# A change to a kernel

A Trainium2 kernel in raw Bass. Each change is traced through the code before it is run; then its result is given, and at the end why.

## The inputs

From the reference program:

~~~python
D_MODEL = 2048
BATCH = 1
SEQ = 256
DEPTH = 1
HEAD_DIM = 128
N_HEADS = D_MODEL // HEAD_DIM
N_FOX_HEADS = N_HEADS // 2
N_NSA_HEADS = N_HEADS - N_FOX_HEADS
NSA_GROUP = 4
NSA_KV_HEADS = N_NSA_HEADS // NSA_GROUP
D_MIX = (N_FOX_HEADS + N_NSA_HEADS) * HEAD_DIM
CMP_BLOCK = 32
CMP_STRIDE = 16
SLC_BLOCK = 64
SLC_TOPK = 16
WINDOW = 512
Q_BLOCK = 128
D_FF = -(-8 * D_MODEL // (3 * 256)) * 256
RMS_EPS = 1e-6
NEG_INF = -1e30
FORCE_SCORE = 1e9
FOX_W = N_FOX_HEADS * HEAD_DIM
NSA_W = N_NSA_HEADS * HEAD_DIM
KV_W = NSA_KV_HEADS * HEAD_DIM
IN_SPLITS = (FOX_W, FOX_W, FOX_W, N_FOX_HEADS, NSA_W, KV_W, KV_W, KV_W, KV_W, KV_W, KV_W, 3 * N_NSA_HEADS)
IN_WIDTH = sum(IN_SPLITS)
N_ATTN_HEADS = 8
ATTN_WIDTH = N_ATTN_HEADS * HEAD_DIM
N_CONV_GROUPS = 8
CONV_CH = N_CONV_GROUPS * HEAD_DIM
MIX_WIDTH = ATTN_WIDTH + CONV_CH
IN_COLS = 3 * ATTN_WIDTH + 2 * CONV_CH
CONV_K = 31
MOBA_BLOCK = 256
MOBA_TOPK = 3
Q_CHUNK = 128
N_MOD = 6
LN_EPS = 1e-5
NEG_INF_2 = -1e30
def setup_inputs(seed=0):
    out = dict(first_inputs(seed))
    for name, value in second_inputs(seed + 1).items():
        if name != "x":
            out[name + "_2"] = value
    return out
def setup_inputs(seed=0):
    import zlib
    import numpy as np
    out = dict(_drawn_inputs(seed))
    spreads = {}
    factors = {'attn_norm': 4.545,
     'fox_q_norm': 8.0,
     'fox_k_norm': 8.0,
     'nsa_q_norm': 8.0,
     'cmp_k_norm': 8.0,
     'slc_k_norm': 8.0,
     'win_k_norm': 8.0,
     'cmp_pos_k': 28.553,
     'cmp_pos_v': 7.786,
     'ffn_norm': 3.858,
     'mix_pre_g_2': 8.0,
     'mix_post_g_2': 181.127,
     'conv_b_2': 57.04,
     'conv_ln_g_2': 171.843,
     'conv_ln_b_2': 179.377,
     'ffn_pre_g_2': 182.105,
     'ffn_post_g_2': 200.0}
    for name, (base, spread) in spreads.items():
        noise = np.random.default_rng([zlib.crc32(name.encode()), seed]).standard_normal(out[name].shape)
        drawn = base * np.exp(spread * noise) if base else spread * noise
        out[name] = __import__('jax').numpy.asarray(drawn.astype(out[name].dtype))
    for name, factor in factors.items():
        out[name] = (out[name] * factor).astype(out[name].dtype)
    return out
~~~

## The kernel

This version passes the check below. Parts that the changes do not touch are left out, as marked.

~~~python
def build_two_blocks(nc, io, out):
    import concourse.bass as bass
    from concourse import mybir
    from contextlib import ExitStack
    F32, F32R = mybir.dt.float32, mybir.dt.float32r
    ACT = mybir.ActivationFunctionType
    ALU = mybir.AluOpType
    AX = mybir.AxisListType
    P = 128
    T, D = io["x"].shape[1], io["x"].shape[2]
    TT = T // P
    KD = D // P
    FF = io["w_gate"].shape[2]
    HD = io["fox_q_norm"].shape[1]
    FOX_H = io["fox_forget_bias"].shape[1]
    NSA_H, NSA_G = 8, 2
    HPG = NSA_H // NSA_G
    CW = 512
# ... lines 19 to 23 left out
    CMP_STRIDE, CMP_BLOCK = 16, io["cmp_pos_k"].shape[1]
# ... lines 25 to 27 left out
    BIG = 1e30
# ... lines 29 to 54 left out
    IN1 = [(0, ("normed", "fq", 0)), (CW, ("normed", "fq", 4)), (2 * CW, ("normed", "fk", 0)),
# ... lines 56 to 59 left out
    S_IN1 = []
# ... lines 61 to 65 left out
    SMALL_OUT = 5
# ... lines 67 to 92 left out
    def ffn(tag, dst, ada_list, f):
# ... lines 94 to 98 left out
        for g, n in enumerate(groups):
# ... lines 100 to 127 left out
            while j < n:
# ... lines 129 to 132 left out
                if trips > 1:
                    body, _ = pair(j, trips, nxt)
                    steps.append(dict(loop=trips, body=body))
                else:
                    body, _ = pair(j, 1, nxt)
# ... lines 138 to 194 left out
    def note(steps, last):
        for s in steps:
            for trip in range(s.get("loop", 1)):
                for c in s.get("body", [s]):
                    p = c["prev"]
                    C = c["C"] + 2 * trip
# ... lines 201 to 209 left out
    READ, n_free = {}, [0, 0]
# ... lines 211 to 217 left out
    JOBS = []
    for h in range(FOX_H):
        JOBS.append(dict(q="fq", k="fk", v="fv", h=h, kv=h, o=h, chunk=h, first=True, last=True, gate=None,
                         table="mask", decay=True, cmp=False))
# ... lines 222 to 227 left out
        JOBS.append(dict(q="mq", k="mk", v="mv", h=h, kv=h, o=N_OUT_1 + h, chunk=h, first=True, last=True,
                         gate=None, table="mask2", decay=False, cmp=False))
    top = ExitStack()
    with top:
        def sb(name, shape, dt=F32, scope=None, side=None):
            kw = {"side": side} if side else {}
            return (scope or top).enter_context(nc.sbuf_tensor(name, shape, dt, **kw))
        def sem(name):
            return top.enter_context(nc.semaphore(name))
# ... lines 237 to 242 left out
        ysb = sb("ysb", [P, TT, CW])
        zsb = sb("zsb", [P, TT, CW])
        ident = sb("ident", [P, P])
# ... lines 246 to 294 left out
        A = ExitStack()
        heads = {n: sb(n, [P, k, T], F32, A) for n, k in
                 (("fq", FOX_H), ("fk", FOX_H), ("nq", NSA_H), ("kc", NSA_G), ("vc", NSA_G), ("ks", NSA_G),
                  ("kw", NSA_G))}
        vals = {n: sb(n, [P, TT, k, HD], F32, A) for n, k in (("fv", FOX_H), ("vs", NSA_G), ("vw", NSA_G))}
# ... lines 300 to 314 stand in the diff
        kc_ss = sb("kc_ss", [64, 3], F32, A)
        kcmpT = sb("kcmpT", [P, 64], F32, A)
        vcmp = sb("vcmp", [P, NSA_G, HD], F32, A)
        cmp_min = sb("cmp_min", [P, TT * NSA_H], F32, A)
        cmp_sum = sb("cmp_sum", [P, TT * NSA_H], F32, A)
        row_min1 = sb("row_min1", [P, 2, TT], F32, A)
        row_sum1 = sb("row_sum1", [P, 2, TT], F32, A)
        row_inv1 = sb("row_inv1", [P, 2, TT], F32, A)
        A.close()
# ... lines 324 to 346 left out
        bank = [top.enter_context(nc.psum_tensor(f"bank{i}", [P, CW], F32)) for i in range(8)]
# ... lines 348 to 350 left out
        MISC = [bank[6], bank[7]]
        raw_loaded = [sem(f"raw_loaded{i}") for i in range(RAW_SLOTS)]
        hi_done, lo_done, parts_used = sem("hi_done"), sem("lo_done"), sem("parts_used")
        acc_free = [sem("acc_free0"), sem("acc_free1")]
        params_loaded, small_loaded = sem("params_loaded"), sem("small_loaded")
        x_loaded = [sem(f"x_loaded{t}") for t in range(TT)]
        tables_made = sem("tables_made")
        cols_turned, cols_ready = sem("cols_turned"), sem("cols_ready")
        c_ready = sem("c_ready")
        ss_act, ms_ready, std_ready, rstd_ready = (sem("ss_act"), sem("ms_ready"), sem("std_ready"),
                                                   sem("rstd_ready"))
        xn_ready_a, xn_ready_d, xn_turned, full_ready = (sem("xn_ready_a"), sem("xn_ready_d"), sem("xn_turned"),
                                                         sem("full_ready"))
        y_gated, small_folded = sem("y_gated"), sem("small_folded")
        act_hi_done, act_lo_done = sem("act_hi_done"), sem("act_lo_done")
        ws_split_hi, ws_split, small_mm, small_out = (sem("ws_split_hi"), sem("ws_split"), sem("small_mm"),
                                                      sem("small_out"))
        head_sq, head_std_ready = sem("head_sq"), sem("head_std_ready")
        turned, turn_out_a, turn_out_d = sem("turned"), sem("turn_out_a"), sem("turn_out_d")
        glu_sig, glu_ready = sem("glu_sig"), sem("glu_ready")
        sig_ready, h_ready, h_turned = sem("sig_ready"), sem("h_ready"), sem("h_turned")
        mid_hi_done, mid_lo_done = sem("mid_hi_done"), sem("mid_lo_done")
        ada_loaded = [sem("ada_loaded0"), sem("ada_loaded1")]
        ada_bias_loaded, ada_used, ada_summed, ada_out = (sem("ada_bias_loaded"), sem("ada_used"),
                                                          sem("ada_summed"), sem("ada_out"))
        gate_loaded = sem("gate_loaded")
# ... lines 377 to 383 stand in the diff
        scored, reduced, exped, scaled, p_turned, p_out, pv_done = (
            sem("scored"), sem("reduced"), sem("exped"), sem("scaled"), sem("p_turned"), sem("p_out"),
            sem("pv_done"))
        o_hi, o_lo = sem("o_hi"), sem("o_lo")
        uT_zero, conv_pool, conv_dve = sem("uT_zero"), sem("conv_pool"), sem("conv_dve")
        ln_sum, ln_d, ln_sq, ln_var, ln_std, ln_y, ln_silu, ln_hi, ln_lo = (
            sem("ln_sum"), sem("ln_d"), sem("ln_sq"), sem("ln_var"), sem("ln_std"), sem("ln_y"), sem("ln_silu"),
            sem("ln_hi"), sem("ln_lo"))
        x_updated, out_stored = sem("x_updated"), sem("out_stored")
        chain_d, chain_a, chain_p = sem("chain_d"), sem("chain_a"), sem("chain_p")
        READ_SEM = {"gate": sig_ready, "up": h_ready, "glu": glu_sig, ("free", 0): acc_free[0],
                    ("free", 1): acc_free[1]}
        def wait_read(eng, C, r=None):
            key, value = READ[C]
            eng.wait_ge(READ_SEM[key], at(value, r, 2))
# ... lines 399 to 410 left out
        def keep(eng, prev, t, put, done):
# ... lines 412 to 422 left out
            elif kind == "plain":
                g = -SCALE if prev[1] == "mq" else 1.0
                put(heads[prev[1]][:, prev[2]:prev[2] + HPC, cols_t], v(0, 4), g).then_inc(done, 1)
            else:
                k = HPC if kind == "normed" else NSA_G
# ... lines 428 to 433 stand in the diff
            for s in steps:
                if "loop" in s:
                    with eng.Fori(0, s["loop"]) as r:
                        for c in s["body"]:
                            do(c, r)
# ... lines 439 to 441 left out
        def _(sp):
# ... lines 443 to 460 left out
            def ada_load(c, r, i):
                a = c["ada"]
                unit = a["A"] + i
# ... lines 464 to 469 left out
                if a["half"] == 0 and i == 0:
                    if unit < 2:
                        sp.wait_ge(tables_made, 2)
                    sp.dma_start(ada_bias[0:1, :], io["ada_b_2"][0:1, bass.ds(n0, CW)]).then_inc(ada_bias_loaded, 16)
            def load(c, r):
                for u in range(c["nu"]):
# ... lines 476 to 479 left out
                    if R == 0:
                        sp.dma_start(w_small[:, :, 0:FOX_H], W["w_in"][:, :, o_ff:o_ff + FOX_H]).then_inc(small_loaded, 16)
                        sp.dma_start(w_small[:, :, FOX_H:N_SMALL], W["w_in"][:, :, o_gt:o_gt + 3 * NSA_H]).then_inc(
# ... lines 483 to 486 left out
                    ada_at = ADA_LATE if c is S_OUT2[0] else ADA_AT
# ... lines 488 to 491 left out
            run(S_IN1, sp, load)
# ... lines 493 to 499 left out
            c0 = S_OUT1[0]
            for u in range(RAW_SLOTS):
                slot_free(c0["R"] + u, None, 0)
                sp.dma_start(raw[:, (c0["R"] + u) % RAW_SLOTS],
                             W["w_out"][:, KPU * u:KPU * u + KPU, 0:CW]).then_inc(
                    raw_loaded[(c0["R"] + u) % RAW_SLOTS], 16)
            def load_out1(c, r):
                if c is c0:
# ... lines 508 to 537 left out
        def _(pool):
            n = [0]
            def link(ins):
                n[0] += 1
                ins.then_inc(chain_p, 1)
                pool.wait_ge(chain_p, n[0])
            for i, val in enumerate((1e-6, 1e-5, 1.0, 0.0)):
                link(pool.memset(consts[:, i:i + 1], val))
            link(pool.memset(ident[:, :], 0.0))
            link(pool.affine_select(out=ident[:, :], in_=ident[:, :], pattern=[[-1, P]],
                                    compare_op=ALU.not_equal, fill=1.0, base=0, channel_multiplier=1))
# ... lines 549 to 556 stand in the diff
            link(pool.iota(dist[:, :], pattern=[[-1, T]], base=P, channel_multiplier=1,
                           allow_small_or_imprecise_dtypes=True))
            for h in range(NSA_H):
                slope = 2.0 ** (-8.0 * (h + 1) / NSA_H)
                link(pool.tensor_scalar(alibi[:, h, :], dist[:, :], slope, None, ALU.mult))
                link(pool.tensor_tensor(alibi[:, h, :], alibi[:, h, :], mask[:, :], ALU.add))
            pat = [[P, TT], [0, NSA_H], [-CMP_STRIDE, 32]]
            base = -(CMP_BLOCK - 1)
            link(pool.iota(cmp_tab[:, :, :, :], pattern=pat, base=base, channel_multiplier=1,
                           allow_small_or_imprecise_dtypes=True))
            for h in range(NSA_H):
                slope = 2.0 ** (-8.0 * (h + 1) / NSA_H)
                link(pool.tensor_scalar(cmp_tab[:, :, h, :], cmp_tab[:, :, h, :], slope, None, ALU.mult))
            link(pool.affine_select(out=cmp_tab[:, :, :, :], in_=cmp_tab[:, :, :, :], pattern=pat,
                                    compare_op=ALU.is_ge, fill=BIG, base=base, channel_multiplier=1))
            pool.memset(ada_bias[:, :], 0.0)
            link(pool.memset(cmp_ok[:, :, :], 1.0))
            link(pool.affine_select(out=cmp_ok[:, :, :], in_=cmp_ok[:, :, :], pattern=[pat[0], pat[2]],
                                    compare_op=ALU.is_ge, fill=0.0, base=base, channel_multiplier=1))
            pool.memset(vcmp[:, :, :], 0.0).then_inc(tables_made, 1)
# ... lines 577 to 582 left out
            link(pool.affine_select(out=mask2[:, :], in_=mask2[:, :], pattern=[[-1, T]], compare_op=ALU.is_ge,
                                    fill=BIG, base=P, channel_multiplier=1))
# ... lines 585 to 588 left out
            for k in range(CONV_K):
                for g in CONV_POOL:
# ... lines 591 to 593 left out
                    if k == 0:
                        ins = pool.tensor_scalar(convT[:, g, t0:], src, wk, cols[:, 86 + g:87 + g], ALU.mult, ALU.add)
                        link(ins)
                    else:
                        link(pool.tensor_scalar(conv_tmp[:, 0, t0:], src, wk, None, ALU.mult))
# ... lines 599 to 604 left out
        def _(pe):
            pe.wait_ge(tables_made, 1)
            pe.wait_ge(params_loaded, 16 * N_PARAM)
            pe.transpose(MISC[0][:, 0:110], rows0[0:110, :], ident[0:110, 0:110])
            pe.transpose(MISC[0][:, 128:192], rows1[:, :], ident[0:64, 0:64])
            for g in range(CONV_G):
                ins = pe.transpose(MISC[1][:, 32 * g:32 * g + CONV_K], conv_rows[:, g * P:(g + 1) * P],
                                   ident[0:CONV_K, 0:CONV_K])
# ... lines 613 to 645 left out
            def small_fold():
                pe.wait_ge(small_folded, 1)
                for t in range(TT):
                    for part in range(2):
                        ins = pe.matmul(MISC[0][:, t * N_SMALL:(t + 1) * N_SMALL],
                                        ysb[0:2 * N_SMALL, 0, t * P:(t + 1) * P],
                                        ident[0:2 * N_SMALL, part * N_SMALL:(part + 1) * N_SMALL],
                                        start=(part == 0), stop=(part == 1))
                ins.then_inc(small_mm, 1)
            def consume(prev, C, r):
                if prev is None or prev[0] in ("value", "keep_a", "add", "gate"):
                    return
                if prev[0] == "up":
# ... lines 659 to 662 left out
                    for t in range(TT):
                        for c in range(HPC):
                            ins = pe.transpose(TURN[t][:, c * P:(c + 1) * P], zsb[:, t, c * P:(c + 1) * P], ident[:, :])
# ... lines 666 to 676 left out
                for t in range(TT):
                    for c in range(k):
                        ins = pe.transpose(TURN[t][:, c * P:(c + 1) * P], ysb[:, t, c * P:(c + 1) * P], ident[:, :])
                ins.then_inc(turned, 1)
            def gemm(c, r, before=lambda u: None, after=lambda u: None):
# ... lines 682 to 684 left out
                for u in range(nu):
# ... lines 686 to 706 left out
                            ins = pe.matmul(A_[t][:, :], l_, w_hi[:, s, kk, :], start=False,
                                            stop=(k == KPU * nu - 1))
                    ins.then_inc(parts_used, 1)
                    after(u)
                    if u == min(4, nu - 3):
# ... lines 712 to 724 stand in the diff
                        if a["blk"] >= 1:
                            pe.wait_ge(ada_out, at(a["blk"], r, 1))
                        if a["kind"] == "col":
                            for j in range(4):
                                ins = pe.matmul(MISC[0][:, j:j + 1], ada_acc[:, j * P:(j + 1) * P], ones[:, 0:1],
                                                start=True, stop=True)
                        else:
                            ins = pe.matmul(MISC[0][:, :], ones[:, :], ada_acc[:, :], start=True, stop=True)
                        ins.then_inc(ada_summed, 1)
            def attend(j0, j1, cost, prob, probT, hook=lambda i: None):
                def scores(j):
                    b, s = JOBS[j], bank[j % 2]
                    if j - j0 >= 2:
                        pe.wait_ge(reduced, 2 * (j - 1))
                    q, k = heads[b["q"]], heads[b["k"]]
                    for t, c0, n in ((0, 0, P), (1, P, T)):
                        ins = pe.matmul(s[:, c0:c0 + n], q[:, b["h"], t * P:(t + 1) * P], k[:, b["kv"], 0:n],
# ... lines 742 to 751 stand in the diff
                    if j - j0 >= 2:
                        pe.wait_ge(p_out, j - 1)
                    for c in range(3):
                        ins = pe.transpose(bank[2 + j % 2][:, c * P:(c + 1) * P], prob[:, j % 2, c * P:(c + 1) * P],
                                           ident[:, :])
                    ins.then_inc(p_turned, 1)
                def values(j):
                    b = JOBS[j]
                    o = bank[4 + b["o"] % 2]
                    pe.wait_ge(p_out, j + 1)
                    if b["first"] and j > j0 and b["o"] - JOBS[j0]["o"] >= 2:
# ... lines 763 to 773 left out
                for i in range(j0, j1 + 3):
                    if i < j1:
                        scores(i)
                    if j0 + 2 <= i < j1 + 2:
                        turn(i - 2)
                    if i >= j0 + 3:
                        values(i - 3)
                    hook(i)
            first_gemm(S_IN1[0], 0)
            run(S_IN1[1:], pe, gemm)
# ... lines 784 to 790 stand in the diff
                if i in (-1, 0):
                    kind, blk = i + 1, (blk_k, blk_v)[i + 1]
                    pe.wait_ge(blk_zero, kind + 1)
                    pe.wait_ge(blk_ready, kind + 1)
                    for j in range(4):
                        R = R_CMP + 4 * kind + j
                        pe.wait_ge(raw_loaded[R % RAW_SLOTS], 16 * (R // RAW_SLOTS + 1))
                        w = raw[:, R % RAW_SLOTS].rearrange("p a n -> p (a n)")
                        for l in range(8):
                            ins = pe.matmul(MISC[kind][0:64, 0:HD], blk[:, 8 * j + l, :], w[:, l * HD:(l + 1) * HD],
                                            start=(j + l == 0), stop=(j == 3 and l == 7))
                        ins.then_inc(cmp_used, 1)
                if i == 1:
                    pe.wait_ge(kc_n, 1)
                    pe.transpose(MISC[0][:, T:T + 64], kcn[:, :], ident[0:64, 0:64]).then_inc(kc_turned, 1)
                if i == 3:
                    pe.wait_ge(kc_ready, 1)
                    pe.wait_ge(vc_ready, 1)
                    for h in range(NSA_H):
                        for t in range(TT):
                            g = h // HPG
                            c0 = (t * NSA_H + h) * 32
                            ins = pe.matmul(MISC[1][:, c0:c0 + 32], heads["nq"][:, h, t * P:(t + 1) * P],
                                            kcmpT[:, 32 * g:32 * g + 32], start=True, stop=True)
                    ins.then_inc(cmp_scored, 1)
                if i == 8:
                    pe.wait_ge(cmp_p, 1)
                    for hh in range(2):
                        for t in range(TT):
                            src = cmp_prob[:, t * NSA_H + hh * 4:t * NSA_H + hh * 4 + 4, :].rearrange(
                                "p h n -> p (h n)")
                            ins = pe.transpose(MISC[0][:, (hh * TT + t) * P:(hh * TT + t + 1) * P], src, ident[:, :])
# ... lines 823 to 835 left out
            def layer_norm(i):
                if i == N_JOB1 + 2:
                    pe.wait_ge(conv_pool, 1)
                    pe.wait_ge(conv_dve, len(early) + len(late))
                    for g in range(CONV_G):
                        ins = pe.matmul(MISC[0][:, 0:T], ones[:, :], convT[:, g, :], start=(g == 0),
                                        stop=(g == CONV_G - 1))
                    ins.then_inc(ln_sum, 1)
                if i == N_JOB1 + 5:
                    pe.wait_ge(ln_sq, 1)
                    for g in range(CONV_G):
                        ins = pe.matmul(MISC[1][:, 0:T], ones[:, :], conv_sq[:, g, :], start=(g == 0),
# ... lines 848 to 854 left out
        def _(act):
            chain = [0]
            def link(ins):
                chain[0] += 1
                ins.then_inc(chain_a, 1)
                act.wait_ge(chain_a, chain[0])
            n_sq = [0]
            def square(i, t, q, src):
                act.activation(ysb[:, 0, :], src, ACT.Square, accum_out=sq_sum[:, i, t, q:q + 1]).then_inc(ss_act, 1)
# ... lines 864 to 895 left out
            def pre(prev, C, r):
# ... lines 897 to 900 left out
                if kind == "gate":
# ... lines 902 to 904 left out
                    for t in range(TT):
                        ins = act.activation(ysb[:, t, :], A_[t][:, :], ACT.Silu).then_inc(sig_ready, 1)
                elif kind == "add" and prev[4] is not None:
                    _, dst, n, how, i = prev
# ... lines 909 to 931 left out
                elif kind == "plain":
                    i = TURNS.index(prev)
                    if i >= 1:
                        act.wait_ge(turned, i)
# ... lines 936 to 953 left out
            def post(prev, C, r):
# ... lines 955 to 966 left out
                act.wait_ge(turned, i + 1)
                keep(act, prev, 0, lambda o, s, g: act.activation(o, s, ACT.Copy, scale=g), turn_out_a)
            def split(c, r, before=lambda u: None, units=None):
                for u in units or range(c["nu"]):
# ... lines 971 to 982 left out
                    if c is S_IN1[SMALL_OUT + 1] and u == 6:
                        act.wait_ge(lf_d, 1)
                        link(act.activation(lf[:, 2], lf[:, 1], ACT.Exp, scale=-1.0))
                        act.activation(lf[:, 3], lf[:, 2], ACT.Ln, bias=consts[:, 2:3]).then_inc(lf_a, 1)
                        act.activation(gate_e[:, :, :], small[:, :, FOX_H:], ACT.Exp, scale=-1.0).then_inc(gate_exp, 1)
# ... lines 988 to 1014 left out
            act.wait_ge(tables_made, 1)
# ... lines 1016 to 1094 left out
        def _(dve):
            chain = [0]
            def link(ins):
                chain[0] += 1
                ins.then_inc(chain_d, 1)
                dve.wait_ge(chain_d, chain[0])
# ... lines 1101 to 1106 left out
            def rows(i, i_stat):
# ... lines 1108 to 1110 left out
                dve.tensor_scalar(ysb[:, i % 2, KPU * P:2 * KPU * P], x_res[:, 1, j * KPU * P:(j + 1) * KPU * P],
                                  rstd[:, i_stat, 1:2], None, ALU.mult).then_inc(xn_ready_d, 1)
            def first_split(c, n, i_stat):
# ... lines 1114 to 1130 left out
                def after(u):
                    low(n * NU + u, u)
                    if n == 0 and u == 1:
                        dve.wait_ge(ws_split_hi, 1)
                        dve.tensor_tensor(ws[:, :, 1, :], w_small[:, :, :], ws[:, :, 0, :].bitcast(F32),
                                          ALU.subtract).then_inc(ws_split, 1)
# ... lines 1137 to 1139 left out
            def low(i, j):
                dve.wait_ge(full_ready, i + 1)
                dve.wait_ge(act_hi_done, i + 1)
                dve.tensor_tensor(act_lo[:, KPU * j:KPU * j + KPU, :].rearrange("p k t -> p (k t)"), zsb[:, i % 2, :],
                                  act_hi[:, KPU * j:KPU * j + KPU, :].bitcast(F32).rearrange("p k t -> p (k t)"),
                                  ALU.subtract).then_inc(act_lo_done, 1)
            def pre(prev, C, r):
# ... lines 1147 to 1150 left out
                if kind == "up":
# ... lines 1152 to 1155 left out
                    for t in range(TT):
                        dve.tensor_tensor(zsb[:, t, :], A_[t][:, :], ysb[:, t, :], ALU.mult).then_inc(h_ready, 1)
                    return
                if kind == "add":
                    _, dst, n, how, i = prev
# ... lines 1161 to 1173 left out
                    if how == "gated_sum":
                        for t in range(TT):
                            dve.wait_ge(ss_act, squares(i) + TT * n + t + 1)
                            o = d[:, t, cols_n]
                            dve.tensor_tensor(o, o, gate_row2[:, cols_n], ALU.mult).then_inc(y_gated, 1)
                    return
                if kind in ("normed", "kv"):
# ... lines 1181 to 1185 left out
                    if i >= 1:
                        dve.wait_ge(turned, i)
# ... lines 1188 to 1194 left out
                elif kind == "glu":
                    i = TURNS.index(prev)
                    dve.wait_ge(turned, i)
                    for t in range(TT):
                        dve.wait_ge(glu_sig, 2 * prev[1] + t + 1)
                        dve.tensor_tensor(ysb[:, t, :], zsb[:, t, :], a_keep[:, t, :], ALU.mult).then_inc(glu_ready, 1)
            def post(prev, C, r):
                if prev is None or prev[0] in ("value", "keep_a", "add", "gate"):
                    return
                if prev[0] == "up":
                    q = prev[1]
                    k0 = at(prev[2], r, 4)
                    for t in range(TT):
                        dve.wait_ge(mid_hi_done, at(2 * q + t + 1, r, 2))
                        dve.tensor_tensor(mid_lo[:, bass.ds(k0, 4), t * P:(t + 1) * P],
                                          TURN[t][:, :].rearrange("p (k t) -> p k t", t=P),
                                          mid_hi[:, bass.ds(k0, 4), t * P:(t + 1) * P].bitcast(F32),
                                          ALU.subtract).then_inc(mid_lo_done, 1)
                    return
                dve.wait_ge(turned, TURNS.index(prev) + 1)
# ... lines 1215 to 1231 left out
            def ada_step(c, r, i):
# ... lines 1233 to 1235 left out
                for kk in range(KPU):
# ... lines 1237 to 1239 left out
                    if k == 0:
# ... lines 1241 to 1243 left out
                        ins = dve.scalar_tensor_tensor(ada_acc[:, :], w, cc, ada_bias[:, :], ALU.mult, ALU.add)
                    else:
                        dve.wait_ge(ada_used, at(2 * unit + kk, r, 16))
                        ins = dve.scalar_tensor_tensor(ada_acc[:, :], w, cc, ada_acc[:, :], ALU.mult, ALU.add)
                    ins.then_inc(ada_used, 1)
            def ada_keep(a, r):
                dve.wait_ge(ada_summed, at(a["blk"] + 1, r, 1))
                if a["kind"] == "col":
                    j0 = a["dst"]
                    dve.tensor_copy(mod_cols[:, bass.ds(at(j0, r, 4), 4)], MISC[0][:, 0:4]).then_inc(ada_out, 1)
                else:
                    row = gate_row1 if a["kind"] == "row" else gate_row2
                    o = row[:, bass.ds(at(a["dst"], r, CW), CW)]
                    dve.tensor_tensor(o, MISC[0][:, :], o, ALU.mult).then_inc(ada_out, 1)
            def split(c, r, before=lambda u: None, after=lambda u: None, units=None):
                nu = c["nu"]
                conv = list(c.get("conv", []))
                for u in units or range(nu):
# ... lines 1262 to 1266 left out
                    dve.tensor_tensor(w_lo[:, U % SPLIT_SLOTS].rearrange("p k n -> p (k n)"),
                                      raw[:, R % RAW_SLOTS].rearrange("p k n -> p (k n)"),
                                      w_hi[:, U % SPLIT_SLOTS].bitcast(F32).rearrange("p k n -> p (k n)"),
                                      ALU.subtract).then_inc(lo_done, 1)
                    after(u)
                    for _ in range(-(-len(conv) // (nu - u))):
# ... lines 1273 to 1276 left out
                    if u == 2 and c is S_OUT1[2]:
# ... lines 1278 to 1280 left out
                    if c is S_IN1[SMALL_OUT + 1] and u == 3:
                        dve.wait_ge(small_mm, 2)
                        dve.tensor_copy(small[:, :, :].rearrange("p t n -> p (t n)"),
                                        MISC[0][:, 0:TT * N_SMALL]).then_inc(small_out, 1)
                    if u == 3:
                        pre(c["prev"], c["C"], r)
                    if c is S_IN1[SMALL_OUT] and u == 3:
                        dve.wait_ge(small_mm, 1)
                        dve.tensor_copy(ysb[0:2 * N_SMALL, 0, 0:T], MISC[0][0:2 * N_SMALL, 0:T]).then_inc(
                            small_folded, 1)
                    if c is S_IN1[SMALL_OUT + 1] and u == 3:
                        dve.wait_ge(small_out, 1)
                        link(dve.tensor_tensor(lf[:, 0], small[:, :, 0:FOX_H],
                                               forget_bias[:, :].unsqueeze(1).to_broadcast([P, TT, FOX_H]), ALU.add))
                        dve.scalar_tensor_tensor(lf[:, 1], lf[:, 0], -1.0, lf[:, 0], ALU.mult, ALU.max).then_inc(lf_d, 1)
# ... lines 1296 to 1309 stand in the diff
                    ada_step(c, r, 3)
                post(c["prev"], c["C"], r)
# ... lines 1312 to 1317 stand in the diff
                        b = JOBS[i]
                        tab = {"mask": lambda: mask[:, :], "mask2": lambda: mask2[:, :],
                               "alibi": lambda: alibi[:, b["h"], :]}[b["table"]]()
                        dve.wait_ge(scored, i + 1)
                        if i - j0 >= 2:
                            dve.wait_ge(exped, 2 * (i - 1))
                        for t, c0, n in ((0, 0, P), (1, P, T)):
# ... lines 1325 to 1330 stand in the diff
                        dve.wait_ge(exped, 2 * j + 2)
                        link(dve.reciprocal(row_inv[:, j % 2, :], row_sum[:, j % 2, :]))
                        if b["gate"] is not None:
                            link(dve.tensor_tensor(row_inv[:, j % 2, :], row_inv[:, j % 2, :],
                                                   gates[:, :, b["gate"]], ALU.mult))
                        for t, c0, n in ((0, 0, P), (1, P, T)):
                            dve.tensor_scalar(prob[:, j % 2, c0:c0 + n], prob[:, j % 2, c0:c0 + n],
                                              row_inv[:, j % 2, t:t + 1], None, ALU.mult).then_inc(scaled, 1)
                    if i >= j0 + 4 and JOBS[i - 4]["last"]:
                        b = JOBS[i - 4]
                        dve.wait_ge(o_hi, b["o"] + 1)
                        dve.tensor_tensor(mid_lo[:, b["chunk"], :], bank[4 + b["o"] % 2][:, 0:T],
                                          mid_hi[:, b["chunk"], :].bitcast(F32), ALU.subtract).then_inc(o_lo, 1)
                    hook(i)
            def gated_add(i_stat, base):
                for t in range(TT):
                    for q in range(D // CW):
                        cols_q = slice(q * CW, (q + 1) * CW)
                        dve.scalar_tensor_tensor(x_res[:, t, cols_q], y_acc[:, t, cols_q], rstd[:, i_stat, t:t + 1],
                                                 x_res[:, t, cols_q], ALU.mult, ALU.add).then_inc(x_updated, 1)
                dve.wait_ge(x_updated, base + TT * (D // CW))
            dve.wait_ge(x_loaded[1], 16)
            for q in range(D // CW):
                x_q = x_res[:, 1, q * CW:(q + 1) * CW]
                link(dve.tensor_tensor_reduce(zsb[:, 1, :], x_q, x_q, 1.0, 0.0, ALU.mult, ALU.add,
# ... lines 1356 to 1359 left out
            dve.tensor_copy(cols[:, 0:110], MISC[0][:, 0:110]).then_inc(cols_ready, 1)
            dve.tensor_copy(pos_cols[:, :], MISC[0][:, 128:192])
            dve.tensor_copy(conv_w_cols[:, :, 0:CONV_K],
                            MISC[1][:, 0:32 * CONV_G].rearrange("p (g k) -> p g k", k=32)[:, :, 0:CONV_K]).then_inc(
                cols_ready, 1)
            dve.wait_ge(cols_ready, 2)
            dve.tensor_scalar(q_gain[:, 0:1], cols[:, 80:81], -SCALE, None, ALU.mult)
            dve.tensor_scalar(q_gain[:, 1:2], cols[:, 82:83], -SCALE, None, ALU.mult)
            link(dve.tensor_copy(norm_scale[:, 0:2, :].rearrange("p n k -> p (n k)"), cols[:, 0:2 * KD]))
            dve.wait_ge(tables_made, 1)
            first_split(S_IN1[0], 0, 0)
            run(S_IN1[1:], dve, split)
            dve.wait_ge(parts_used, U_CMP)
            dve.wait_ge(gates_ready, 1)
            def compressed(i):
                if i in (-2, -1):
                    kind, blk, src = ((0, blk_k, "kc"), (1, blk_v, "vc"))[i + 2]
                    for g in range(NSA_G):
                        for j in range(2):
# ... lines 1379 to 1381 left out
                            ins = dve.tensor_tensor(blk[:, 16 * j:16 * j + 16, 32 * g:32 * g + N_CMP], tok,
                                                    pc.unsqueeze(2).to_broadcast([P, 16, N_CMP]), ALU.add)
                    ins.then_inc(blk_ready, 1)
                early_split(S_OUT1[0], i, N_JOB1)
                if i == 0:
                    dve.wait_ge(kc_std, 1)
                    link(dve.reciprocal(kc_ss[:, 2:3], kc_ss[:, 1:2]))
                    dve.tensor_scalar(kcn[:, :], MISC[0][0:64, 0:HD], kc_ss[:, 2:3], None, ALU.mult).then_inc(kc_n, 1)
                if i == 2:
                    dve.wait_ge(cmp_used, 8)
                    dve.wait_ge(tables_made, 2)
                    for q in range(4):
                        for g in range(NSA_G):
                            ins = dve.tensor_copy(vcmp[32 * q:32 * q + 16, g, :], MISC[1][32 * g:32 * g + 16, 0:HD])
                    ins.then_inc(vc_ready, 1)
                    dve.wait_ge(kc_turned, 1)
                    dve.tensor_scalar(kcmpT[:, :], MISC[0][:, T:T + 64], cols[:, 83:84], None, ALU.mult).then_inc(
                        kc_ready, 1)
                if i == 4:
                    dve.wait_ge(cmp_scored, 1)
                    link(dve.tensor_tensor(cmp_cost[:, :, :].rearrange("p h n -> p (h n)"), MISC[1][:, :],
                                           cmp_tab[:, :, :, :].rearrange("p t h n -> p (t h n)"), ALU.add))
                    link(dve.tensor_reduce(cmp_min[:, :], cmp_cost[:, :, :], AX.X, ALU.min))
                    dve.tensor_tensor(cmp_cost[:, :, :], cmp_cost[:, :, :],
                                      cmp_min[:, :].unsqueeze(2).to_broadcast([P, TT * NSA_H, 32]),
                                      ALU.subtract).then_inc(cmp_shift, 1)
                if i == 6:
                    dve.wait_ge(cmp_exp, 1)
                    probs4 = cmp_prob[:, :, :].rearrange("p (t h) n -> p t h n", t=TT)
                    link(dve.tensor_tensor(probs4, probs4,
                                           cmp_ok[:, :, :].unsqueeze(2).to_broadcast([P, TT, NSA_H, 32]), ALU.mult))
                    link(dve.tensor_reduce(cmp_sum[:, :], cmp_prob[:, :, :], AX.X, ALU.add))
                    link(dve.tensor_scalar(cmp_sum[:, :], cmp_sum[:, :], 1e-30, None, ALU.max))
                    link(dve.reciprocal(cmp_min[:, :], cmp_sum[:, :]))
                    link(dve.tensor_tensor(cmp_min[:, :].rearrange("p (t h) -> p t h", t=TT),
                                           cmp_min[:, :].rearrange("p (t h) -> p t h", t=TT),
                                           gates[:, :, :].rearrange("p t (h b) -> p t h b", b=3)[:, :, :, 0], ALU.mult))
# ... lines 1419 to 1424 stand in the diff
            dve.wait_ge(c_ready, 1)
            split(S_OUT1[0], None, units=range(EARLY, NU))
            run(S_OUT1[1:], dve, split)
            def last_add(prev, C, U, kept=None):
                dve.wait_ge(parts_used, U)
# ... lines 1430 to 1441 left out
            for i in range(2):
                sh, sc = 2 * i * KD, (2 * i + 1) * KD
                dve.tensor_copy(norm_shift[:, 2 + i, :], mod_cols[:, sh:sh + KD])
                link(dve.scalar_tensor_tensor(norm_scale[:, 2 + i, :], mod_cols[:, sc:sc + KD], 1.0,
                                              cols[:, (2 + i) * KD:(3 + i) * KD], ALU.add, ALU.mult))
# ... lines 1447 to 1452 left out
            def layer_norm(i):
                if i == N_JOB1 + 3:
                    dve.wait_ge(ln_sum, 1)
                    link(dve.tensor_scalar(conv_mu[:, :], MISC[0][:, 0:T], 1.0 / CONV_CH, None, ALU.mult))
                    dve.tensor_tensor(convT[:, :, :], convT[:, :, :],
                                      conv_mu[:, :].unsqueeze(1).to_broadcast([P, CONV_G, T]),
                                      ALU.subtract).then_inc(ln_d, 1)
                early_split(S_OUT2[0], i, len(JOBS))
                if i == len(JOBS) + 1:
                    dve.wait_ge(ln_std, 1)
                    dve.reciprocal(conv_rs[:, :], conv_rs[:, :]).then_inc(ln_d, 1)
                if i == len(JOBS) + 3:
                    dve.wait_ge(ln_d, 2)
                    for half in range(2):
                        part = convT[:, half * CONV_G // 2:(half + 1) * CONV_G // 2, :]
                        dve.tensor_tensor(part, part, conv_rs[:, :].unsqueeze(1).to_broadcast([P, CONV_G // 2, T]),
                                          ALU.mult).then_inc(ln_y, 1)
            def conv_lo(u):
                if u in (EARLY + 1, EARLY + 3):
# ... lines 1472 to 1474 left out
                    dve.tensor_tensor(mid_lo[:, CONV_G + k0:CONV_G + k1, :], convT[:, k0:k1, :],
                                      mid_hi[:, CONV_G + k0:CONV_G + k1, :].bitcast(F32), ALU.subtract).then_inc(
                        ln_lo, 1)
            attend(N_JOB1, len(JOBS), cost2, prob2, row_min2, row_sum2, row_inv2, layer_norm)
# ... lines 1479 to 1496 left out
def kernel(**inputs):
# ... lines 1498 to 1503 left out
    for name in INPUTS:
        a = np.ascontiguousarray(inputs[name])
        arrays[f"in_{name}"] = a
        io[name] = nc.dram_tensor(f"in_{name}", a.shape, mybir.dt.from_np(a.dtype), kind="ExternalInput").ap()
# ... lines 1508 to 1512 left out
~~~

## The check

Each version is built for the chip and then run in the instruction-level simulator with its race detector on. The run must end, and the outputs must be finite and agree with the reference within bounds. A version can fail by a data race, a semaphore race, a deadlock, NaN or inf, wrong values, a read of memory that it has not written, or a refusal by the build. The simulator fills memory that was never written with NaN and refuses most reads of bytes that still belong to an earlier tile.

## Change 1, to the kernel above

~~~diff
--- before.py
+++ after.py
@@ -300,15 +300,14 @@
         ws = sb("ws", [P, KD, 2, N_SMALL], F32R, A)
         small = sb("small", [P, TT, N_SMALL], F32, A)
         forget_bias = sb("forget_bias", [P, FOX_H], F32, A)
-        upper = sb("upper", [P, T], F32, A)
+        upper = sb("upper", [P, P], F32, A)
+        after_key = sb("after_key", [P, T], F32, A)
         mask = sb("mask", [P, T], F32, A)
         dist = sb("dist", [P, T], F32, A)
         alibi = sb("alibi", [P, NSA_H, T], F32, A)
         cmp_tab = sb("cmp_tab", [P, TT, NSA_H, 32], F32, A)
         cmp_ok = sb("cmp_ok", [P, TT, 32], F32, A)
         lf = sb("lf", [P, 6, TT, FOX_H], F32, A)
-        decay = sb("decay", [FOX_H, T], F32, A)
-        minus_eye = sb("minus_eye", [FOX_H, FOX_H], F32, A)
         gates = sb("gates", [P, TT, 3 * NSA_H], F32, A)
         gate_e = sb("gate_e", [P, TT, 3 * NSA_H], F32, A)
         kcn = sb("kcn", [64, HD], F32, A)
@@ -377,7 +376,7 @@
         blk_zero, blk_ready, cmp_used = sem("blk_zero"), sem("blk_ready"), sem("cmp_used")
         kc_std, kc_n, kc_turned, kc_ready, vc_ready = (sem("kc_std"), sem("kc_n"), sem("kc_turned"),
                                                        sem("kc_ready"), sem("vc_ready"))
-        lf_a, lf_d, lf_cum, decay_ready = sem("lf_a"), sem("lf_d"), sem("lf_cum"), sem("decay_ready")
+        lf_a, lf_d, span_ready = sem("lf_a"), sem("lf_d"), sem("span_ready")
         gate_exp, gates_ready = sem("gate_exp"), sem("gates_ready")
         cmp_scored, cmp_shift, cmp_exp, cmp_p, cmp_pT, cmp_pT_out = (
             sem("cmp_scored"), sem("cmp_shift"), sem("cmp_exp"), sem("cmp_p"), sem("cmp_pT"), sem("cmp_pT_out"))
@@ -428,6 +427,8 @@
                 gain = {"fq": q_gain[:, 0:1], "fk": cols[:, 81:82], "nq": q_gain[:, 1:2],
                         "ks": cols[:, 84:85], "kw": cols[:, 85:86]}[prev[1]]
                 put(heads[prev[1]][:, prev[2]:prev[2] + k, cols_t], v(0, k), gain).then_inc(done, 1)
+        def span_of(j):
+            return ysb[:, j % 2, 0:T].rearrange("p (t q) -> p t q", q=P)
         def squares(i):
             return i * TT * (D // CW) - (D // CW if i else 0)
         def run(steps, eng, do):
@@ -549,8 +550,11 @@
             link(pool.memset(ones[:, :], 1.0))
             pool.memset(norm_shift[:, 0:2, :], 0.0).then_inc(tables_made, 1)
             link(pool.memset(upper[:, :], 1.0))
-            link(pool.affine_select(out=upper[:, :], in_=upper[:, :], pattern=[[1, T]], compare_op=ALU.is_ge,
+            link(pool.affine_select(out=upper[:, :], in_=upper[:, :], pattern=[[1, P]], compare_op=ALU.is_ge,
                                     fill=0.0, base=0, channel_multiplier=-1))
+            link(pool.memset(after_key[:, :], 1.0))
+            link(pool.affine_select(out=after_key[:, P:T], in_=after_key[:, P:T], pattern=[[-1, P]],
+                                    compare_op=ALU.is_ge, fill=0.0, base=-1, channel_multiplier=1))
             link(pool.memset(mask[:, :], 0.0))
             link(pool.affine_select(out=mask[:, :], in_=mask[:, :], pattern=[[-1, T]], compare_op=ALU.is_ge,
                                     fill=BIG, base=P, channel_multiplier=1))
@@ -712,13 +716,6 @@
                         consume(c["prev"], C, r)
                     if c is S_IN1[SMALL_OUT] and u == 6:
                         small_fold()
-                    if c is S_IN1[SMALL_OUT + 2] and u == 3:
-                        pe.wait_ge(lf_d, 2)
-                        pe.wait_ge(tables_made, 2)
-                        o = MISC[0][0:FOX_H, 0:T]
-                        pe.matmul(o, lf[:, 5, 0, :], upper[:, :], start=True, stop=False)
-                        pe.matmul(MISC[0][0:FOX_H, P:T], lf[:, 5, 1, :], upper[:, 0:P], start=False,
-                                  stop=True).then_inc(lf_cum, 1)
                     a = c["ada"]
                     if a and a["half"] == 1 and u == 5:
                         pe.wait_ge(ada_used, at(2 * (a["A"] + 4), r, 16))
@@ -742,10 +739,12 @@
                                         start=True, stop=not b["decay"])
                         if b["decay"]:
                             h = b["h"]
-                            pe.matmul(s[:, c0:c0 + n], decay[:, t * P:(t + 1) * P],
-                                      minus_eye[:, h:h + 1].to_broadcast([FOX_H, n]), start=False, stop=False)
-                            ins = pe.matmul(s[:, c0:c0 + n], ident[0:FOX_H, h:h + 1].to_broadcast([FOX_H, P]),
-                                            decay[:, 0:n], start=False, stop=True)
+                            pe.wait_ge(span_ready, j + 1)
+                            if t == 1:
+                                pe.matmul(s[:, c0:c0 + P], lf[:, 5, 0, h:h + 1].to_broadcast([P, P]),
+                                          after_key[:, P:T], start=False, stop=False)
+                            ins = pe.matmul(s[:, c0:c0 + n], span_of(j)[:, t, :], after_key[:, T - n:T], start=False,
+                                            stop=True)
                     ins.then_inc(scored, 1)
                 def turn(j):
                     pe.wait_ge(scaled, 2 * j + 2)
@@ -784,7 +783,6 @@
             consume(LAST1, C_IN1, None)
             wait_read(pe, C_IN1 - 2)
             wait_read(pe, C_IN1 - 1)
-            pe.wait_ge(decay_ready, 1)
             pe.wait_ge(turn_out_a, len(IN1) - 2)
             pe.wait_ge(turn_out_d, len(IN1) - 2)
             def compressed(i):
@@ -1296,14 +1294,10 @@
                         link(dve.tensor_scalar(lf[:, 4], lf[:, 0], 0.0, None, ALU.min))
                     if c is S_IN1[SMALL_OUT + 2] and u == 1:
                         dve.wait_ge(lf_a, 1)
-                        dve.tensor_tensor(lf[:, 5], lf[:, 4], lf[:, 3], ALU.subtract).then_inc(lf_d, 1)
+                        dve.tensor_tensor(lf[:, 5], lf[:, 3], lf[:, 4], ALU.subtract).then_inc(lf_d, 1)
                         dve.wait_ge(gate_exp, 1)
                         link(dve.tensor_scalar(gate_e[:, :, :], gate_e[:, :, :], 1.0, None, ALU.add))
                         dve.reciprocal(gates[:, :, :], gate_e[:, :, :]).then_inc(gates_ready, 1)
-                        dve.tensor_scalar(minus_eye[:, :], ident[0:FOX_H, 0:FOX_H], -1.0, None, ALU.mult)
-                    if c is S_IN1[SMALL_OUT + 2] and u == 6:
-                        dve.wait_ge(lf_cum, 1)
-                        dve.tensor_copy(decay[:, :], MISC[0][0:FOX_H, 0:T]).then_inc(decay_ready, 1)
                 if u < nu - 1:
                     return
                 if c["ada"] and nu < 7:
@@ -1312,6 +1306,11 @@
             def early_split(c, i, j1):
                 if j1 - 2 <= i < j1 - 2 + EARLY:
                     split(c, None, units=[i - (j1 - 2)])
+            def spans(j):
+                h = JOBS[j]["h"]
+                for t in range(TT):
+                    ins = dve.tensor_scalar(span_of(j)[:, t, :], upper[:, :], lf[:, 5, t, h:h + 1], None, ALU.mult)
+                ins.then_inc(span_ready, 1)
             def attend(j0, j1, cost, prob, row_min, row_sum, row_inv, hook=lambda i: None):
                 for i in range(j0, j1 + 4):
                     if i < j1:
@@ -1325,6 +1324,8 @@
                             dve.tensor_tensor_reduce(cost[:, i % 2, c0:c0 + n], bank[i % 2][:, c0:c0 + n],
                                                      tab[:, T - n:T], 1.0, 3.0e38, ALU.add, ALU.min,
                                                      row_min[:, i % 2, t:t + 1]).then_inc(reduced, 1)
+                        if i + 2 < j1 and JOBS[i + 2]["decay"]:
+                            spans(i + 2)
                     if j0 < i <= j1:
                         j = i - 1
                         b = JOBS[j]
@@ -1419,6 +1420,10 @@
                     dve.tensor_tensor(cmp_prob[:, :, :], cmp_prob[:, :, :],
                                       cmp_min[:, :].unsqueeze(2).to_broadcast([P, TT * NSA_H, 32]),
                                       ALU.mult).then_inc(cmp_p, 1)
+            dve.wait_ge(lf_d, 2)
+            dve.wait_ge(turned, len([c for _, c in IN1 if c[0] != "value"]))
+            spans(0)
+            spans(1)
             compressed(-2)
             compressed(-1)
             attend(0, N_JOB1, cost1, prob1, row_min1, row_sum1, row_inv1, compressed)
~~~

### Trace

1. The hunks in diff order.
 - Allocation: `upper` shrinks to [P,P], `after_key` [P,T] is new, and `decay` and `minus_eye` go.
 - Semaphores: `lf_cum` and `decay_ready` go, `span_ready` is new.
 - `span_of(j)` is a view of `ysb[:, j % 2, 0:T]` as [P,2,P].
 - Pool: `upper` is selected over P columns. `after_key` is filled with ones, then selected in columns P:T.
 - PE gemm: the cumulative matmuls into MISC[0] go, with `pe.wait_ge(lf_d, 2)` and `pe.wait_ge(tables_made, 2)`.
 - PE `scores`: `span_ready` wait, one half-width matmul at t=1, and one span matmul per t.
 - PE: `decay_ready` wait goes.
 - DVE split: the sign of `lf[:, 5]` flips; `minus_eye`, the `lf_cum` wait and the `decay` copy go.
 - DVE: `spans(j)` is added, called inside `attend` for i+2.
 - DVE: before `compressed(-2)`, waits on `lf_d` and `turned`, then `spans(0)` and `spans(1)`.

2. Space. Per partition: `upper` -512 B, `after_key` +1024 B, `decay` -1024 B, `minus_eye` -32 B, so the total shrinks by 544 B. Later tensors in scope A move. Buffers allocated after `A.close()` may overlap different A tensors than before, but their lines are left out.

3. Are the values right? The old `lf[:, 5]` was min(x,0) - ln(1+e^-|x|), the log sigmoid, and the cost added -D_q + D_k. The new `lf[:, 5]` is its negative, so the cost must add the sum of it over k < m <= q. `upper[m,q]` keeps 1 where q-m >= 0. `after_key[m,P+k]` keeps 1 where -1+m-k >= 0, so m > k. At t=0, `after_key[:, 128:256]` gives k < m <= q inside block 0. At t=1, n=256: columns 0:128 are ones, and every m <= q of block 1 counts for a block 0 key; columns 128:256 give the block 1 keys. The half-width matmul adds, for any query of block 1, the block 0 positions m > k, into s[:,128:256]. All terms are present, once each.

4. Accumulation flags. For decay jobs the q·k matmul has start=True, stop=False. At t=1 it covers columns 128:384; the middle one adds to 128:256 with start=False; the last covers 128:384 with stop=True. The t=0 group is complete before the t=1 start clears the bank's bits, and per the Trainium skill's PSUM page only bits are cleared, not data. Width is 384 of 512 fp32. The values survive.

5. Operands. The [P,1] column `lf[:, 5, 0, h:h+1]` broadcast to [P,P] as a stationary operand is the same form as the removed `ident[...]` broadcast. `span_of(j)[:, t, :]` is a contiguous [128,128] slice. The scalar in `spans` is a [P,1] fp32 operand. All begin at partition 0. Legal.

6. `span_ready` counts. Does every `scores(j)` find j+1? `spans(0)` and `spans(1)` give 2. DVE at i=0 gives 3, at i=3 gives 6, at i=5 gives 8 for job 7. At i=6 `JOBS[8]["decay"]` is false, because the 8 fox jobs come first. PE at j=2 needs `reduced` 2, from DVE i=0, then `span_ready` 3, issued right after it. At j=7 it needs 8. DVE at i=5 needs `scored` 6 and `exped` 8. There is no cycle.

7. Slot reuse. `spans(2)` overwrites slot 0, read by `scores(0)`. DVE has passed `dve.wait_ge(scored, 1)` at i=0, and `scored` rides on the last matmul; matmuls complete in program order. At i=5, `spans(7)` overwrites span 5 after `scored` 6. Closed.

8. First use of `ysb`. Could PE still be transposing from it? The wait is `turned` >= the number of non-value entries of IN1. The PE gate `turn_out_a, len(IN1) - 2` agrees with two value entries. PE issues the last of those transposes inside the input gemms, without depending on the spans. That wait closes the read of the old contents. Whether ACT uses `ysb` as scratch for the compressed-key squares lies in left-out lines. After attention, ACT's squares come behind `scored` and `reduced`, so that side is ordered.

9. `lf[:, 5]` reaches DVE by `dve.wait_ge(lf_d, 2)`, with increments at `lf[:, 1]` and `lf[:, 5]`. PE reads `lf[:, 5, 0]` after `span_ready` 1. Both ordered.

10. Who orders `upper` for DVE? Previously only PE read it, after `pe.wait_ge(tables_made, 2)`. Pool signals `tables_made` 1 on the `norm_shift` memset, and writes `upper` after that. The second increment is on the `vcmp` memset, after `upper`, `after_key` and `mask`. `spans(0)` reads `upper` on DVE. The printed DVE waits before it are `tables_made` 1, `parts_used`, `gates_ready`, `lf_d` 2 and `turned`. The `dve.wait_ge(tables_made, 2)` stands in `compressed` at i == 2, after `spans(0)` through `spans(3)` have been issued.

11. Could the order come indirectly? `lf_d` and `gates_ready` are DVE's own, fed by ACT, whose printed wait is `tables_made` 1. `turned` comes from PE, whose printed wait is now also `tables_made` 1; the wait for 2 left with the removed block. SP waits for `tables_made` 2 only for the first ada units. DVE's `c_ready` wait before `S_OUT1` places the ada work after this attention. `chain_p` is waited on by Pool alone. No printed edge connects Pool's `upper` write to the DVE read.

12. The other tables. DVE at i=0 reads `mask`, formerly ordered through PE's wait and then `lf_cum` or `scored`. PE reads `after_key` in `scores(0)`. PE's `blk_zero` wait in `compressed(-1)` may supply an edge if Pool makes that increment after the tables and the call precedes `attend`; those lines are left out. Such an edge comes too late for `spans(0)`, which waits only for `turned`.

13. Removed `decay_ready` and `lf_cum`: they guarded MISC[0] for the cumulative result, which no longer exists. DVE's `small` copy from MISC[0] completes before `lf[:, 0]` through `small_out`. PE's next MISC[0] write, kind 0 of the compressed keys, waits for `blk_ready`, a later DVE event. Closed.

14. Weighing. Arithmetic, flags, slots and counts hold. The forecast fault is DVE's read of `upper` in `spans(0)`, with no path from Pool's second `tables_made` increment; `mask` and possibly `after_key` lose their order from the same removed wait. Pool has likely finished in time, so values would look right, but the race detector should report it. The remaining doubt is an unseen wait for `tables_made` 2 on ACT, PE or DVE during the input gemms.

Verdict before the run: it fails with a data race (chance of passing: 30 in 100).

### Result

The version failed with a data race.

~~~text
RaceCondition: Single-core race (core 0)
READ(upper) without proper synchronization with prior op WRITE(upper) which is Pool instruction #15, but this READ is only synchronized with Pool instructions through #13.
Prior Instruction I-2398 :  PL TensorScalarAffineSelect wait:S[chain_p]>=8 out=[dt.float32@upper_set:[[128, 128], [1, 128]]] in=[R[Pool_zero], dt.float32@upper_set:[[128, 128], [1, 128]]] base=0 pattern=[[1, 128]] channel_multiplier=-1 compare_op=AluOpType.is_ge fill_value=nan  update:S[chain_p]++1
Current Instruction I-16753 : DVE TensorScalarPtr wait:S[turned]>=9 out=[dt.float32@ysb_set:[[1024, 128], [1, 128]]] in=[dt.float32@upper_set:[[128, 128], [1, 128]], dt.float32@lf_set+80:[[96, 128], [1, 1]]] op0=AluOpType.mult reverse0=False op1=AluOpType.bypass reverse1=False apply_transpose=False is_tensor_scalar_addr=False is_scalar_tensor_tensor=False is_tensor_tensor_scan=False negate_second_output=False 
~~~

## Trying a fix

Step 10 found this: the read of `upper` by `spans(0)` on DVE is ordered only through Pool instruction #13, while Pool's `TensorScalarAffineSelect` writing `upper` is #15. A DVE wait for `tables_made` 2 before `spans(0)` must supply that edge; `span_ready` then carries it to PE for `after_key`.

~~~diff
--- before.py
+++ after.py
@@ -1421,4 +1421,5 @@
                                       cmp_min[:, :].unsqueeze(2).to_broadcast([P, TT * NSA_H, 32]),
                                       ALU.mult).then_inc(cmp_p, 1)
+            dve.wait_ge(tables_made, 2)
             dve.wait_ge(lf_d, 2)
             dve.wait_ge(turned, len([c for _, c in IN1 if c[0] != "value"]))
~~~

The second `tables_made` increment follows Pool's linked writes of `upper`, `after_key` and `mask`, so all their reads in the attention become ordered. Pool's printed work before it waits only on `chain_p`, so no cycle appears, and no count or size changes. The remaining risk is a hidden second race: ACT scratch use of `ysb`, or a later tensor that overlaps the moved scope A layout, both in left-out lines. Chance of passing: 77 in 100.

The patched version passed the check.

The run confirms that the wait cures the race and that no second fault shows in the simulator; the patched version was not run on a chip. It holds the first spans, and the DVE work behind them, until Pool's tables through `vcmp` are made, which is more than the read of `upper` needs, and it makes the `tables_made` 2 wait at `i == 2` redundant. "must supply that edge" is too strong: a PE wait for 2 before the last counted transpose would reach DVE through `turned`. The forecast's `ysb` and overlap risks were guesses at left-out lines.

## Why change 1 failed

The deciding rule is in the Trainium skill's architecture page: engines run in parallel and synchronize only through semaphores. Before the change, only PE read `upper`, and `pe.wait_ge(tables_made, 2)` protected it.

The hazard is real on a chip, but Pool writes `upper` early and DVE reads it after the input projections, so stale data is unlikely. Not run.

The trace in hindsight. Steps 10 and 11 decided it by following both `tables_made` increments and finding no DVE path to the second.

Step 10 stops one short in "after `spans(0)` through `spans(3)` have been issued": at i == 2 `spans(4)` is also issued before `hook(i)`. Its list of printed DVE waits before `spans(0)` is incomplete as well, since `cols_ready`, `full_ready`, `act_hi_done`, `small_mm`, `small_out`, `lf_a` and `gate_exp`, among others, also stand there; the message shows that none of them carries enough of Pool's progress. Step 12 is false in "which waits only for `turned`": `dve.wait_ge(lf_d, 2)` also precedes `spans(0)`, though it adds no order after the write of `upper`. Step 14 goes too far in saying that `mask` and possibly `after_key` lose their order: `after_key` is new and had none to lose, and whether `mask` is left without an edge rests on the left-out `blk_zero` lines of step 12.

The 544 B saving, the 384 columns and the `span_ready` counts recount correctly.

Step 12's `blk_zero` edge rested on left-out lines, as did step 8's remark on ACT scratch. The message settles the doubt about an unseen wait reaching DVE. In the patched version the DVE wait orders `mask`, and `span_ready` carries that order to PE for `after_key`, so neither gap of step 12 remains.

To carry over. When a change removes a block with its waits and moves a table's read to another engine, check which increment of a counted semaphore follows the table's write, and that the new reader waits for that value directly or through a chain before its first read.
